# A change to a kernel

A Trainium2 kernel in Tile. Each change is traced through the code before it is run; then its result is given, and at the end why.

## The inputs

From the reference program:

~~~python
D_MODEL = 2048
BATCH = 1
SEQ = 256
DEPTH = 1
N_META = 16
HEAD_DIM = 64
RWKV_HEADS = 16
RWKV_WIDTH = RWKV_HEADS * HEAD_DIM
FOX_HEADS = 16
FOX_WIDTH = FOX_HEADS * HEAD_DIM
DECAY_LORA = 96
AAA_LORA = 96
GATE_LORA = 256
D_FF = -(-8 * D_MODEL // (3 * 256)) * 256
Q_BLOCK = 128
RMS_EPS = 1e-6
GN_EPS = 64e-5
ATTN_SCALE = HEAD_DIM ** -0.5
RWKV_SPLITS = (RWKV_WIDTH, 2 * RWKV_WIDTH, 3 * RWKV_WIDTH,
               3 * RWKV_WIDTH + DECAY_LORA, 3 * RWKV_WIDTH + DECAY_LORA + AAA_LORA)
RWKV_COLS = 3 * RWKV_WIDTH + DECAY_LORA + AAA_LORA + GATE_LORA
FOX_SPLITS = (FOX_WIDTH, 2 * FOX_WIDTH, 3 * FOX_WIDTH)
FOX_COLS = 3 * FOX_WIDTH + FOX_HEADS
N_IN = RWKV_COLS + FOX_COLS + 2 * D_MODEL
kernel_name = 'hybrid_rwkv7_fox_meta_gated_block'
F32 = jnp.float32
_drawn_inputs = setup_inputs
def setup_inputs(seed: int = 0) -> dict:
    key = jax.random.key(seed)
    ks = jax.random.split(key, 24)
    nrm = lambda k, shape, scale: jax.random.normal(k, shape, F32) * scale
    Dp = DEPTH
    return {
        'x': nrm(ks[0], (BATCH, SEQ, D_MODEL), 1.0),
        'meta_tokens': nrm(ks[1], (N_META, D_MODEL), 1.0),
        'norm1_g': 1.0 + nrm(ks[2], (Dp, D_MODEL), 0.05),
        'w_in': nrm(ks[3], (Dp, D_MODEL, N_IN), D_MODEL ** -0.5),
        'rwkv_mu': jax.random.uniform(ks[4], (Dp, RWKV_COLS), F32, 0.0, 1.0),
        'rwkv_w0': jax.random.uniform(ks[5], (Dp, RWKV_WIDTH), F32, -5.0, -1.0),
        'rwkv_w2': nrm(ks[6], (Dp, DECAY_LORA, RWKV_WIDTH), 0.5 * DECAY_LORA ** -0.5),
        'rwkv_a0': nrm(ks[7], (Dp, RWKV_WIDTH), 0.1),
        'rwkv_a2': nrm(ks[8], (Dp, AAA_LORA, RWKV_WIDTH), 0.5 * AAA_LORA ** -0.5),
        'rwkv_g2': nrm(ks[9], (Dp, GATE_LORA, RWKV_WIDTH), GATE_LORA ** -0.5),
        'rwkv_k_k': 0.85 + nrm(ks[10], (Dp, RWKV_WIDTH), 0.05),
        'rwkv_k_a': 1.0 + nrm(ks[11], (Dp, RWKV_WIDTH), 0.05),
        'rwkv_r_k': nrm(ks[12], (Dp, RWKV_HEADS, HEAD_DIM), 0.1),
        'rwkv_gn_w': 1.0 + nrm(ks[13], (Dp, RWKV_WIDTH), 0.05),
        'rwkv_gn_b': nrm(ks[14], (Dp, RWKV_WIDTH), 0.01),
        'fox_q_norm_g': 1.0 + nrm(ks[15], (Dp, HEAD_DIM), 0.05),
        'fox_k_norm_g': 1.0 + nrm(ks[16], (Dp, HEAD_DIM), 0.05),
        'fox_f_bias': jax.random.uniform(ks[17], (Dp, FOX_HEADS), F32, 1.0, 4.0),
        'w_branch_a': nrm(ks[18], (Dp, RWKV_WIDTH, D_MODEL), RWKV_WIDTH ** -0.5),
        'w_branch_b': nrm(ks[19], (Dp, FOX_WIDTH, D_MODEL), FOX_WIDTH ** -0.5),
        'w_o': nrm(ks[20], (Dp, D_MODEL, D_MODEL), D_MODEL ** -0.5),
        'norm2_g': 1.0 + nrm(ks[21], (Dp, D_MODEL), 0.05),
        'w_gate_up': nrm(ks[22], (Dp, D_MODEL, 2 * D_FF), D_MODEL ** -0.5),
        'w_down': nrm(ks[23], (Dp, D_FF, D_MODEL), D_FF ** -0.5),
    }
def setup_inputs(seed=0):
    import zlib
    import numpy as np
    out = dict(_drawn_inputs(seed))
    spreads = {}
    factors = {'rwkv_w2': 6.449,
     'rwkv_a0': 4.238,
     'rwkv_k_k': 21.54,
     'rwkv_k_a': 3.464,
     'rwkv_gn_w': 3.502,
     'rwkv_gn_b': 28.693,
     'fox_q_norm_g': 7.979,
     'fox_k_norm_g': 5.95}
    for name, (base, spread) in spreads.items():
        noise = np.random.default_rng([zlib.crc32(name.encode()), seed]).standard_normal(out[name].shape)
        drawn = base * np.exp(spread * noise) if base else spread * noise
        out[name] = __import__('jax').numpy.asarray(drawn.astype(out[name].dtype))
    for name, factor in factors.items():
        out[name] = (out[name] * factor).astype(out[name].dtype)
    return out
~~~

## The kernel

This version passes the check below. Parts that the changes do not touch are left out, as marked.

~~~python
import math
from contextlib import ExitStack
import concourse.bass as bass
import concourse.tile as tile
from concourse import mybir
from concourse._compat import with_exitstack
from concourse.masks import make_identity
F32 = mybir.dt.float32
F32R = mybir.dt.float32r
I32 = mybir.dt.int32
AF = mybir.ActivationFunctionType
ALU = mybir.AluOpType
AX = mybir.AxisListType
PSUM = bass.MemoryType.PSUM
DRAM = bass.MemoryType.DRAM
P = 128
D = 2048
NMETA = 16
T = 256
L = NMETA + T
HD = 64
MR = HD + NMETA
W = 1024
DFF = 5632
RMS_EPS = 1e-6
GN_EPS = 64e-5
KAPPA = math.exp(-0.5)
NEG = -1.0e30
R1, R2 = 0.703952253, 2.38924456
ROOT = 0.375 * R1
KT = D // P
C_FOX = 3520
C_FL = 6592
C_GATE = 6608
COLS = {}
NCOL = 0
for _n, _k in (("n1", 16), ("mu", 24), ("mu_w", 1), ("mu_a", 1), ("mu_g", 2), ("w0", 8), ("a0", 8), ("k_k", 8),
               ("k_a", 8), ("r_k", 8), ("gn_w", 8), ("gn_b", 8), ("q_g", 1), ("k_g", 1), ("n2", 16)):
    COLS[_n] = NCOL
    NCOL += _k
NLO = 464
RAWB = 3
WB = 3
ZB = 6
MB = 4
EB = 8
GATEB = 3
PSM = 4
LANES = 112
BETWEEN = 2
MIX = 0.47
HOP = 3050
PREP = 5200
LANE = 24000
GAP = 250
LERP = 2800
BIAS = 7000
STEP = 1000
NORM = 4200
SUMS = 2000
X_RS = 1400
X_SPREAD = 1400
X_V = 1900
X_SC = 1600
X_EXP = 1100
X_DIV = 2600
X_PT = 1400
Y_SQ = 1400
Y_SPREAD = 3300
Y_KK = 2900
Y_DECAY = 1400
Y_AB = 4400
Y_MAT = 2900
Y_NEXT = 2300
Y_BONUS = 1200
Y_TRBK = 1400
Y_TRV = 1100
Y_TR0 = 1600
Y_RHS = 1400
Y_U = 1400
Y_XT = 1400
Y_QT = 1200
Y_GN = 1400
FORGET = 14000
SCALES = 2500
@with_exitstack
def hybrid_block(ctx, tc, A, out, dbg=None):
    nc = tc.nc
    dbg = dbg or {}
    x = A["x"][0]
    w_in = A["w_in"][0]
    def dump(name, ap):
        if name in dbg:
            nc.sync.dma_start(dbg[name], ap)
    cp = ctx.enter_context(tc.tile_pool(name="cp", bufs=1))
    wp = ctx.enter_context(tc.tile_pool(name="wp", bufs=1))
    psm = ctx.enter_context(tc.tile_pool(name="psm", bufs=PSM, space=PSUM))
    psa = ctx.enter_context(tc.tile_pool(name="psa", bufs=8 - PSM, space=PSUM))
    dp = ctx.enter_context(tc.tile_pool(name="dp", bufs=1, space=DRAM))
    def main_ps(name):
        return psm.tile([P, 512], F32, tag="main", name=name)
    def aux_ps(name):
        return psa.tile([P, 512], F32, tag="aux", name=name)
    ident = cp.tile([P, P], F32, tag="ident", name="ident")
    make_identity(nc, ident)
    bones = cp.tile([P, P], F32R, tag="bones", name="bones")
    bsum = cp.tile([P, 2], F32, tag="bsum", name="bsum")
    nc.gpsimd.memset(bsum, 0.0)
    mup = cp.tile([P, P], F32, tag="mup", name="mup")
    cmask = cp.tile([P, P], F32, tag="cmask", name="cmask")
# ... lines 111 to 113 left out
    for h in range(2):
        rows = slice(h * HD, (h + 1) * HD)
        nc.gpsimd.memset(bsum[rows, h:h + 1], 1.0)
        nc.gpsimd.memset(mup[rows, :], 1.0)
        for i, op in enumerate((ALU.is_gt, ALU.is_ge)):
            v = mup[rows, i * HD:(i + 1) * HD]
            nc.gpsimd.affine_select(out=v, in_=v, compare_op=op, fill=0.0, base=0,
# ... lines 121 to 123 left out
    lunit = cp.tile([LANES, 11, 32], F32, tag="lunit", name="lunit")
# ... lines 125 to 134 left out
    scanm = cp.tile([P, L], F32, tag="scanm", name="scanm")
# ... lines 136 to 138 left out
    ones = cp.tile([P, 1], F32, tag="ones", name="ones")
    nc.gpsimd.memset(ones, 1.0)
    allones = cp.tile([P, P], F32R, tag="allones", name="allones")
    nc.gpsimd.tensor_copy(allones, ones.to_broadcast([P, P]))
    xp_pool = tc.tile_pool(name="xp", bufs=1, reuse_waits="tile")
    xp = xp_pool.__enter__()
    xhl = xp.tile([P, KT, 2, L], F32R, tag="xhl", name="xhl")
    xh, xl = xhl[:, :, 0, :], xhl[:, :, 1, :]
    rsb = xp.tile([P, L], F32, tag="rsb", name="rsb")
    lo_pool = tc.tile_pool(name="lo", bufs=1, reuse_waits="tile")
    lo = lo_pool.__enter__()
    y_pool = tc.tile_pool(name="yp", bufs=1, side="right", reuse_waits="tile")
    yp = y_pool.__enter__()
    ya = yp.tile([P, 8, T], F32, tag="ya", name="ya")
    yb = yp.tile([P, 8, T], F32, tag="yb", name="yb")
    fx_pool = tc.tile_pool(name="fx", bufs=1, side="right", reuse_waits="tile")
    fx = fx_pool.__enter__()
    rw_pool = tc.tile_pool(name="rw", bufs=1, side="right", reuse_waits="tile")
    rw = rw_pool.__enter__()
    def et(name):
        return rw.tile([P, 2, L], F32, tag="e", name=name, bufs=EB)
    def ot(name):
        return rw.tile([P, 2, T], F32, tag="o", name=name, bufs=3)
    def mt(name):
        return rw.tile([P, 8, HD], F32, tag="m", name=name, bufs=MB)
    def st_(name):
        return rw.tile([P, 2, HD], F32, tag="s", name=name, bufs=6)
    def nkt(name):
        return rw.tile([P, 2, 8, 2 * HD], F32, tag="nk", name=name, bufs=1)
    def bst(tag, name):
        return rw.tile([P, 2, 8, HD], F32, tag=tag, name=name, bufs=1)
    def s2t(name):
        return rw.tile([P, 2, 2, HD], F32, tag="s2", name=name, bufs=4)
    def zt_(name):
        return rw.tile([P, 274], F32, tag="z", name=name, bufs=ZB)
    vcol = cp.tile([P, NCOL], F32, tag="vcol", name="vcol")
    qk8 = cp.tile([P, 1], F32, tag="qk8", name="qk8")
    def vc(name, i=0):
        c = COLS[name] + i
        return vcol[:, c:c + 1]
    xs = {}
    def xload(i):
        xs[i] = et(f"xs{i}")
        nc.sync.dma_start(xs[i], A["hT"][:, 2 * i:2 * i + 2, :])
    raw0 = wp.tile([P, 1024], F32, tag="raw", name="raw", bufs=RAWB)
    xs[0] = et("xs0")
    nc.sync.dma_start(raw0[:, :NLO], A["lora"][0][:, :NLO])
    nc.scalar.dma_start(xs[0][:, 0], A["hT"][:, 0])
    nc.sync.dma_start(raw0[:, NLO:2 * NLO], A["lora"][0][:, NLO:])
    nc.scalar.dma_start(vcol, A["cols"])
    nc.sync.dma_start(xs[0][:, 1], A["hT"][:, 1])
    xload(1)
    rs1 = cp.tile([P, 3], F32, tag="rs1", name="rs1")
    eps1 = cp.tile([P, 3], F32, tag="eps1", name="eps1")
    xsum = fx.tile([P, 2, L], F32, tag="bias", name="xsum", bufs=1)
    def xsplit(i, m):
        k, src = 2 * i + m, xs[i][:, m, :]
        nc.scalar.activation(xh[:, k, :], src, AF.Copy, scale=vc("n1", k))
        nc.vector.scalar_tensor_tensor(xl[:, k, :], src, vc("n1", k), xh[:, k, :].bitcast(F32),
                                       op0=ALU.mult, op1=ALU.subtract)
    def squares(i):
        if i == 0:
            nc.scalar.activation(xsum, xs[i], AF.Square)
            return
        nc.scalar.activation(xs[i], xs[i], AF.Square)
        nc.vector.tensor_tensor(xsum, xsum, xs[i], op=ALU.add)
    def rsqrt_steps(pool, y, x, shape, tag):
        t = shape if pool is None else pool.tile(shape, F32, tag=tag, name=tag)
        nc.vector.tensor_scalar(y.bitcast(I32), x.bitcast(I32), -0.5, 1595932665.0, op0=ALU.mult, op1=ALU.add)
        nc.vector.tensor_tensor(t, y, y, op=ALU.mult)
        nc.vector.scalar_tensor_tensor(t, x, -1.0, t, op0=ALU.mult, op1=ALU.mult)
        nc.vector.scalar_tensor_tensor(y, t, R2, y, op0=ALU.add, op1=ALU.mult)
        yield STEP
        nc.vector.tensor_tensor(t, y, y, op=ALU.mult)
        nc.vector.scalar_tensor_tensor(t, x, -R1 * R1, t, op0=ALU.mult, op1=ALU.mult)
        nc.vector.scalar_tensor_tensor(t, t, 10.0 / 3.0, t, op0=ALU.add, op1=ALU.mult)
        nc.vector.tensor_scalar(t, t, ROOT, 5.0 * ROOT, op0=ALU.mult, op1=ALU.add)
        nc.vector.tensor_tensor(y, t, y, op=ALU.mult)
        yield STEP
    def rsqrt_small(*args):
        for _ in rsqrt_steps(*args):
            pass
    def rstd1():
        parts = [et(f"{n}1").bitcast(F32R) for n in ("xqh", "xql")]
        split(*parts, xsum)
        def back():
            ps = aux_ps("rms1")[:, :L]
            for i in range(4):
                nc.tensor.matmul(ps, allones, parts[i % 2][:, i // 2, :], start=i == 0, stop=i == 3)
            ms = zt_("ms1")[:, :L]
            nc.vector.tensor_scalar(ms, ps, 1.0 / D, RMS_EPS, op0=ALU.mult, op1=ALU.add)
            rt = zt_("rt1")[:, :L]
            rsqrt_small(None, rsb, ms, rt, None)
        return back
    order = tc.manual_schedule(engines={nc.tensor.engine, nc.vector.engine, nc.scalar.engine})
    order.__enter__()
    zw = yb.rearrange("p g t -> p (g t)")[:, :P]
    nc.vector.memset(zw, 0.0)
    pz = aux_ps("warmup")[:, :P]
    for i in range(7):
        nc.tensor.matmul(pz, zw, zw, start=True, stop=True)
    def wload(parts, n, between=None):
        raw = wp.tile([P, 1024], F32, tag="raw", name="raw", bufs=RAWB)
        wh = wp.tile([P, 1024], F32R, tag="wh", name="wh", bufs=WB)
        wl = wp.tile([P, 1024], F32R, tag="wl", name="wl", bufs=WB)
        res = []
        for prow, c0, shape, srcs in parts:
            size = 1
            for d in shape:
                size *= d
            names = " ".join(f"d{i}" for i in range(len(shape)))
            kw = {f"d{i}": d for i, d in enumerate(shape)}
            def v(t):
                return t[:prow, c0:c0 + size].rearrange(f"p ({names}) -> p {names}", **kw)
            for sel, src in srcs:
                nc.sync.dma_start(v(raw)[sel], src)
            if between is not None:
                between(len(res))
            cs_ = slice(c0, c0 + size)
            nc.scalar.activation(wh[:prow, cs_], raw[:prow, cs_], AF.Copy)
            nc.vector.tensor_tensor(wl[:prow, cs_], raw[:prow, cs_], wh[:prow, cs_].bitcast(F32), op=ALU.subtract)
            res.append((v(wh), v(wl)))
        return res
    ALL = slice(None)
    def kblock(ap):
        return ap.rearrange("(k p) c -> p k c", p=P)
    def mm3(ps, wh, wl, ah, al, first, last):
        nc.tensor.matmul(ps, wh, ah, start=first, stop=False)
        nc.tensor.matmul(ps, wh, al, start=False, stop=False)
        nc.tensor.matmul(ps, wl, ah, start=False, stop=last)
    pending = []
    streams = []
    clock = [0.0, 0.0, 0.0]
    def spawn(gen, delay):
        streams.append([clock[0] + delay, gen])
    def stage(st):
        try:
            st[0] = clock[0] + (next(st[1]) or HOP)
        except StopIteration:
            streams.remove(st)
    def pe_mm(out_, lhsT, rhs, start, stop, skip=False):
        clock[2] += 4 * max(lhsT.shape[-1], rhs.free_size()) / 2.4
        nc.tensor.matmul(out_, lhsT, rhs, start=start, stop=stop, skip_group_check=skip)
    def pe_tr(out_, in_, ident_):
        clock[2] += P / 2.4
        nc.tensor.transpose(out_, in_, ident_)
    def slot(ns):
        clock[0] += ns
        if clock[0] < clock[1]:
            return
        due = [st for st in streams if st[0] <= clock[0]]
        if due:
            clock[2] = 0.0
            stage(min(due, key=lambda st: st[0]))
            clock[1] = clock[0] + max(GAP, MIX * clock[2])
    def finish_job():
        if pending:
            pending.pop()()
    def run(jobs):
        for load, mul in jobs:
            w = load()
            finish_job()
            pending.append(lambda w=w, mul=mul: mul(w))
    def drain():
        finish_job()
        while streams:
            stage(min(streams, key=lambda st: st[0]))
    def mm2(ps, wh, wl, act, first, last):
        if last:
            nc.tensor.matmul(ps[:, :T], wl, act[:, 0, :], start=False, stop=False)
        nc.tensor.matmul(ps.rearrange("p (a t) -> p a t", a=2), wh, act, start=first, stop=last)
        if not last:
            nc.tensor.matmul(ps[:, :T], wl, act[:, 0, :], start=False, stop=False)
    def halves(dst, ps):
        nc.scalar.activation(dst, ps[:, :T], AF.Copy)
        nc.vector.tensor_tensor(dst, dst, ps[:, T:], op=ALU.add)
    def cm_jobs(wap, nk, act, n0, n, post, alloc=main_ps, name="cm", two=True):
        box = []
        cols = wap.shape[1]
        nm, kb = cols // P, 1024 // cols
        def mk(q):
            def load():
                return wload([(P, 0, [kb, cols], [((ALL,), kblock(wap[q * kb * P:(q + 1) * kb * P, :]))])], 1024)
            def mul(w):
                (wh, wl), = w
                if q == 0:
                    box.extend(alloc(f"{name}_{m}") for m in range(nm))
                for m in range(nm):
                    ms = slice(m * P, (m + 1) * P)
                    for k in range(kb):
                        kt = q * kb + k
                        a = act[:, kt, :, n0:n0 + n]
                        if n == T and two:
                            mm2(box[m], wh[:, k, ms], wl[:, k, ms], a, kt == 0, kt == nk - 1)
                        else:
                            mm3(box[m][:, :n], wh[:, k, ms], wl[:, k, ms], a[:, 0], a[:, 1], kt == 0, kt == nk - 1)
                        slot(3 * n / 2.4)
# ... lines 336 to 339 left out
    def lerp(ps, rows, mucol, dst, full, later=None):
        z = zt_("z")
        d = zt_("zd")
        if full:
            nc.gpsimd.memset(z[:rows, 0:1], 0.0)
            nc.vector.tensor_tensor(z[:rows, 1:1 + L], ps[:rows, :L], rsb[:rows], op=ALU.mult)
            pr, cu, n = z[:rows, 0:L], z[:rows, 1:1 + L], L
        else:
            nc.vector.tensor_tensor(z[:rows, 0:T + 2], ps[:rows, :T + 2], rsb[:rows, NMETA - 2:], op=ALU.mult)
            pr, cu, n = z[:rows, 1:T + 1], z[:rows, 2:T + 2], T
        if later is None:
            nc.vector.tensor_tensor(d[:rows, :n], pr, cu, op=ALU.subtract)
        else:
            nc.gpsimd.tensor_tensor(d[:rows, :n], pr, cu, op=ALU.subtract)
        def finish():
            nc.vector.scalar_tensor_tensor(dst, d[:rows, :n], mucol, cu, op0=ALU.mult, op1=ALU.add)
            if later is not None:
                later.append(1)
            return
            yield
        if later is None:
            next(finish(), None)
        else:
            spawn(finish(), LERP)
    def split(hi, lo_, src):
        nc.scalar.activation(hi, src, AF.Copy)
        nc.vector.tensor_tensor(lo_, src, hi.bitcast(F32), op=ALU.subtract)
    twh = lo.tile([96, L], F32R, tag="twh", name="twh")
    twl = lo.tile([96, L], F32R, tag="twl", name="twl")
    adh = lo.tile([96, L], F32R, tag="adh", name="adh")
    adl = lo.tile([96, L], F32R, tag="adl", name="adl")
    sgh = lo.tile([P, 2, T], F32R, tag="sgh", name="sgh")
    sgl = lo.tile([P, 2, T], F32R, tag="sgl", name="sgl")
    flr = slice(96, 112)
    fl = et("fl")[:, 0, :]
    ncd = dp.tile([16, L], F32, tag="ncd", name="ncd")
    cq = cp.tile([P, 2, 16], F32, tag="cq", name="cq")
    rsk = cp.tile([P, 3], F32, tag="rsk", name="rsk")
    gate_done = []
    def lora_jobs():
        box = []
        def mk(q):
            def load():
                raw = raw0 if q == 0 else wp.tile([P, 1024], F32, tag="raw", name="raw", bufs=RAWB)
                wh = wp.tile([P, 1024], F32R, tag="wh", name="wh", bufs=WB)
                wl = wp.tile([P, 1024], F32R, tag="wl", name="wl", bufs=WB)
                if q > 0:
                    nc.sync.dma_start(raw[:, :2 * NLO], A["lora"][q])
                if 0 < q < 7:
                    xload(q + 1)
                for k in range(2):
# ... lines 391 to 394 left out
                    if q > 0 or k > 0:
                        nc.scalar.activation(wh[:, cs], raw[:, cs], AF.Copy)
                    nc.vector.tensor_tensor(wl[:, cs], raw[:, cs], wh[:, cs].bitcast(F32), op=ALU.subtract)
                squares(q)
                return [t[:, :2 * NLO].rearrange("p (k c) -> p k c", k=2) for t in (wh, wl)]
            def mul(w):
                if q == 0:
                    box.extend((main_ps if i < 2 else aux_ps)(f"lo{i}") for i in range(4))
                pw, pa, pg0, pg1 = box[:4]
                wh, wl = w
                outs = ((pw, 0, 96, 0, L), (pa, 96, 112, 0, L), (pg0, 208, P, 14, T + 2), (pg1, 208 + P, P, 14, T + 2))
                for k in range(2):
                    kt = q * 2 + k
                    if q == 0:
                        for i, (w_, x_) in enumerate(((wh, xh), (wh, xl), (wl, xh))):
                            for ps, c0, m, n0, n in outs:
                                nc.tensor.matmul(ps[:m, :n], w_[:, k, c0:c0 + m], x_[:, kt, n0:n0 + n],
                                                 start=kt == 0 and i == 0, stop=False)
                        continue
                    for ps, c0, m, n0, n in outs:
                        mm3(ps[:m, :n], wh[:, k, c0:c0 + m], wl[:, k, c0:c0 + m],
                            xh[:, kt, n0:n0 + n], xl[:, kt, n0:n0 + n], False, kt == KT - 1)
                if q == 6:
                    box.append(rstd1())
                if q == 7:
                    nc.vector.tensor_scalar(qk8, vc("q_g"), vc("k_g"), HD ** -0.5, op0=ALU.mult, op1=ALU.mult)
                    spawn(token_scales(*box), SCALES)
            return load, mul
        return [mk(q) for q in range(8)]
    def token_scales(pw, pa, pg0, pg1, back):
        back()
        lora_post(pw, pa, pg0, pg1)
        spawn(forget_gate(), FORGET)
        return
        yield
# ... lines 430 to 474 left out
    def tiles(n):
        return [(n - T, P), (n - P, P)] + ([(0, NMETA)] if n > T else [])
    def head_sums(dst, sqs, n, name):
        ps = aux_ps(name)
        if n > T:
            nc.gpsimd.memset(dst, 1.0)
        for i, (t0, w) in enumerate(tiles(n)):
            for m in range(2):
                c = 4 * i + 2 * m
                pe_mm(ps[:w, c:c + 2], sqs[m][:, t0:t0 + w], bsum, start=True, stop=True)
        return [(dst[:w, 4 * i:4 * i + 4], ps[:w, 4 * i:4 * i + 4]) for i, (_, w) in enumerate(tiles(n))]
    def spread(rs, m, n, name):
        tl = tiles(n)
        ex = et(name).rearrange("p m t -> p (m t)")[:, :3 * P].rearrange("p (i c) -> p i c", c=P)
        nc.scalar.activation(ex[:, :len(tl), :].rearrange("p i (h d) -> p i h d", h=2),
                             rs.rearrange("p (i m h) -> p i m h", m=2, h=2)[:, :, m, :].unsqueeze(3).to_broadcast(
                                 [P, len(tl), 2, HD]), AF.Copy)
        def back():
            ps = aux_ps(name)[:, :n]
            for i, (t0, w) in enumerate(tl):
                pe_tr(ps[:, t0:t0 + w], ex[:w, i, :], ident[:w, :w])
            return ps
        return back
    def rwkv_jobs(g):
# ... lines 499 to 503 left out
        def post(nm, off, full):
            def f(pss):
                for m in range(2):
                    mc = vc("mu", off // P + g * 2 + m)
                    dst = box[nm]
                    lerp(pss[m], P, mc, dst[:, m, :] if full else dst[:, m, :T], full, box["done"])
            return f
        for nm, off, full in (("k", 1024, True), ("v", 2048, True), ("r", 0, False)):
            n0, n = (0, L) if full else (14, T + 2)
            jobs += cm_jobs(w_in[:, off + c0:off + c0 + 256], KT, xhl, n0, n, post(nm, off, full), name=f"{nm}{g}")
        def load():
            cs_ = slice(c0, c0 + 256)
            return wload([(96, 0, [2, 256], [((ALL, 0), A["rwkv_w2"][0][:, cs_]), ((ALL, 1), A["rwkv_a2"][0][:, cs_])]),
                          (P, 512, [2, 256], [((ALL,), kblock(A["rwkv_g2"][0][:, cs_]))])], 1024)
        def mul(w):
# ... lines 519 to 526 left out
            for nm, i, dh, dl, bname in (("sig", 0, twh, twl, "w0"), ("aa", 1, adh, adl, "a0")):
                dst = box[nm] = et(f"{nm}{g}")
                for m in range(2):
                    ms = slice(m * P, (m + 1) * P)
                    ps = (aux_ps if i == 0 else main_ps)(f"{nm}{g}{m}")[:, :L]
                    mm3(ps, uh[:, i, ms], ul[:, i, ms], dh, dl, True, True)
                    nc.scalar.activation(dst[:, m, :], ps, AF.Sigmoid, bias=vc(bname, 2 * g + m))
            spawn(rwkv_bg(g, box), HOP)
        jobs.append((load, mul))
        return jobs
    def hb(h):
        return slice(h * HD, (h + 1) * HD)
    def tok(c):
        return slice(0, HD) if c < 0 else slice(NMETA + c * HD, NMETA + (c + 1) * HD)
    def bcast(ap, n):
        return ap.unsqueeze(1).to_broadcast([P, n, ap.shape[1]])
    def rwkv_bg(g, box):
        kr, vr, rr, sg_, ag, gg = (box[n] for n in ("k", "v", "r", "sig", "aa", "gg"))
        rr = rr[:, :, :T]
        vi = lambda n, m: vc(n, 2 * g + m)
        while len(box["done"]) < 6:
            yield GAP
# ... lines 549 to 554 left out
        for m in range(2):
            nc.scalar.activation(kk[:, m, :], kr[:, m, :], AF.Copy, scale=vi("k_k", m))
        nc.scalar.activation(sq, kk, AF.Square)
        yield Y_SQ
        kn_ = rw.tile([P, 12], F32, tag="kn", name=f"kn{g}", bufs=2)
        kr_ = rw.tile([P, 12], F32, tag="kn", name=f"kr{g}", bufs=2)
# ... lines 561 to 573 left out
        nc.vector.tensor_tensor(ex, cs, sg_, op=ALU.subtract)
        nc.scalar.activation(ex, ex, AF.Exp, scale=-KAPPA)
        nc.scalar.activation(dd, cs, AF.Exp, scale=-KAPPA)
        nc.scalar.activation(cs, cs, AF.Exp, scale=KAPPA)
        di = cs
        yield Y_DECAY
        ar = rw.tile([P, 2, 2, L], F32, tag="ar", name=f"ar{g}", bufs=1)
        nc.vector.scalar_tensor_tensor(ar[:, 0], kk, -1.0, ex, op0=ALU.mult, op1=ALU.mult)
        nc.vector.tensor_tensor(kk, kk, ag, op=ALU.mult)
        bk = rw.tile([P, 2, 4, 2, HD], F32, tag="bk", name=f"bk{g}", bufs=1)
        bk0 = s2t(f"bk0{g}")
        nc.gpsimd.memset(bk0, 0.0)
        def scaled(i, src):
            body = lambda t: t[:, :, NMETA:].rearrange("p m (c t) -> p m c t", t=HD)
            nc.vector.tensor_tensor(bk[:, :, :, i, :], body(src), body(di), op=ALU.mult)
            nc.vector.tensor_tensor(bk0[:, :, i, 0:NMETA], src[:, :, 0:NMETA], di[:, :, 0:NMETA], op=ALU.mult)
        scaled(0, kk)
        nc.vector.tensor_tensor(ar[:, 1, :, NMETA:], rr, dd[:, :, NMETA:], op=ALU.mult)
        dc = rw.tile([P, 2, 4], F32, tag="dc", name=f"dc{g}", bufs=2)
# ... lines 593 to 599 left out
        split(*parts, sq[:, :, :T])
        yield Y_AB
        NK = nkt(f"NK{g}")
        NK0 = s2t(f"NK0{g}")
# ... lines 604 to 623 left out
        d1 = dp.tile([36, 32, 32], F32, tag="d1", name=f"d1{g}", bufs=2)
        d2 = dp.tile([32, 33, 32], F32, tag="d2", name=f"d2{g}", bufs=2)
        d3 = dp.tile([4, 16, 32], F32, tag="d3", name=f"d3{g}", bufs=2)
        ln = rw.tile([LANES, 32, 32], F32, tag="ln", name=f"ln{g}", bufs=1)
# ... lines 628 to 638 left out
        N12 = rw.tile([P, 8, 32], F32, tag="n12", name=f"N12{g}", bufs=1)
# ... lines 640 to 647 left out
        for m in range(2):
            ps = aux_ps(f"bs{g}{m}")[:, :T]
            for i, part in enumerate(parts):
                clock[2] += T / 2.4
                nc.tensor.matmul(ps, bones, part[:, m, :], start=i == 0, stop=i == 1)
            nc.vector.tensor_tensor(bo[:, m, :], ps, vr[:, m, NMETA:], op=ALU.mult)
            nc.gpsimd.tensor_scalar(bo[:, m, :], bo[:, m, :], vi("gn_b", m), None, op0=ALU.add)
        yield Y_BONUS
        BK, SV = (bst(t, f"{t}{g}") for t in ("bt", "sv"))
# ... lines 657 to 659 left out
        for m in range(2):
# ... lines 661 to 663 left out
            nc.scalar.activation(BK[:, :, 4 * m:4 * m + 4, :].rearrange("p h c d -> p c h d"),
                                 ps.rearrange("p (c h d) -> p c h d", h=2, d=HD), AF.Copy)
            yield Y_TRBK
        ps = aux_ps(f"trv{g}")
# ... lines 668 to 671 left out
        for cc in range(2):
            nc.scalar.activation(SV[HD:, :, cc::2, :].rearrange("p h i d -> p i h d"),
                                 ps[hb(cc), :].rearrange("p (i h d) -> p i h d", h=2, d=HD), AF.Copy)
        yield Y_TRV
        ps = aux_ps(f"tr0{g}")
        for m in range(2):
            pe_tr(ps[:, m * P:(m + 1) * P], bk0[:, m].rearrange("p x t -> p (x t)"), ident)
            pe_tr(ps[:NMETA, (2 + m) * P:(3 + m) * P], vr[:, m, 0:NMETA], ident)
        nc.scalar.activation(BK0.rearrange("p h m d -> p m h d"),
                             ps[:, 0:2 * P].rearrange("p (m h d) -> p m h d", h=2, d=HD), AF.Copy)
        nc.scalar.activation(SV0[HD:HD + NMETA].rearrange("p h m d -> p m h d"),
                             ps[:NMETA, 2 * P:].rearrange("p (m h d) -> p m h d", h=2, d=HD), AF.Copy)
        yield Y_TR0
        lx = rw.tile([LANES, 11, 32], F32, tag="lx", name=f"lx{g}", bufs=1)
        lt = mt(f"lt{g}").rearrange("p i v -> p (i v)")[:LANES, :352].rearrange("p (i t) -> p i t", t=32)
        X, X0 = mt(f"X{g}"), st_(f"X0{g}")
        nc.gpsimd.memset(X, 0.0)
        nc.gpsimd.memset(X0, 0.0)
        nc.gpsimd.tensor_copy(lx, lunit)
        for s_ in range(31):
            n, w = s_ // 3 + 1, 31 - s_
            tv, xv = lt[:, 0:n, s_ + 1:], lx[:, 0:n, s_ + 1:]
            nc.vector.tensor_tensor(tv, lx[:, 0:n, s_:s_ + 1].to_broadcast([LANES, n, w]),
                                ln[:, s_:s_ + 1, s_ + 1:].to_broadcast([LANES, n, w]), op=ALU.mult)
            nc.vector.tensor_tensor(xv, xv, tv, op=ALU.add)
            if s_ % 4 == 3:
                yield STEP
        for j in range(3):
            n = 11 if j < 2 else 10
            nc.sync.dma_start(d2[:, j:j + 3 * n - 2:3, :], lx[32 * j:32 * j + 32, :n])
        for j in range(4):
            nc.sync.dma_start(d3[:, j::4, :], lx[96 + 4 * j:100 + 4 * j, :4])
        d2v = d2.rearrange("(h i q) r t -> h q r i t", h=2, q=2)
        for h in range(2):
            for q in range(2):
                nc.sync.dma_start(X[h * HD + 32 * q:h * HD + 32 * q + 32, :, 32 * q:32 * q + 32], d2v[h, q, :32])
            nc.sync.dma_start(X0[h * HD:h * HD + 16, :, 0:32], d3.rearrange("(h m) r t -> h r m t", h=2)[h])
        yield LANE
        pv2 = lambda ps: ps[:, :2 * HD].rearrange("p (m v) -> p m v", v=HD)
        mh = [(m, h) for m in range(2) for h in range(2)]
        def step(c, S, BK, SV, NK, X, Y):
            last, first = c == 3, c < 0
            nt = NMETA if first else HD
            ii = lambda m: m if first else m * 4 + c
            mine = slice(0, 2) if first else slice(c, c + 5, 4)
            S0 = S[-1]
            ps = aux_ps(f"rhs{g}{c}")
            for m, h in mh:
                pe_mm(ps[hb(h), m * HD:(m + 1) * HD], NK[:, h, ii(m), 0:HD], SV[:, h, ii(m), :],
                                 start=True, stop=True)
            R = st_(f"R{g}{c}")
            nc.scalar.activation(R, pv2(ps), AF.Copy)
            yield Y_RHS
            ps = aux_ps(f"u{g}{c}")
# ... lines 726 to 745 left out
            if not last:
                S2 = st_(f"S{g}{c}")
                dcb = dc[:, :, c + 1:c + 2].to_broadcast([P, 2, HD])
                src = pv2(ps)
                if not first:
                    Sa = st_(f"Sa{g}{c}")
                    nc.vector.tensor_tensor(Sa, src, S0, op=ALU.add)
                    src = Sa
                for h in range(2):
                    nc.vector.tensor_tensor(SVm[0:HD, h, c + 1:c + 6:4, :], src[hb(h)], dcb[hb(h)], op=ALU.mult)
                nc.vector.tensor_tensor(S2, src, dcb, op=ALU.mult)
                S.append(S2)
            if not first:
                nc.scalar.activation(Y.rearrange("p (m c) v -> p m c v", m=2)[:, :, c, :], pv2(psy), AF.Copy)
            yield HOP
        S = [None]
        SVm = SV
        meta_steps = step(-1, S, BK0, SV0, NK0, X0, None)
        XT = rw.tile([P, 8, 32], F32, tag="xt", name=f"XT{g}", bufs=1)
        QT = rw.tile([P, 8, 32], F32, tag="qt", name=f"QT{g}", bufs=1)
# ... lines 766 to 773 left out
        for h in range(2):
            nc.scalar.activation(QT[dn(h)].rearrange("p i s -> p (i s)"), ps[dn(h), 0:256], AF.Copy)
        next(meta_steps)
        yield Y_QT
# ... lines 778 to 781 left out
        for h in range(2):
            nc.scalar.activation(X[up(h), :, 32:64], ps[up(h), 0:256].rearrange("p (i t) -> p i t", t=32), AF.Copy)
        yield from meta_steps
        Y = mt(f"Y{g}")
        for c in range(4):
            yield from step(c, S, BK, SV, NK, X, Y)
        s1 = rw.tile([P, 8], F32, tag="g8", name=f"s1{g}", bufs=4)
        s2 = rw.tile([P, 8], F32, tag="g8", name=f"s2{g}", bufs=4)
        nc.vector.tensor_reduce(s1, Y, axis=AX.X, op=ALU.add)
        nc.vector.tensor_scalar(s1, s1, 1.0 / HD, None, op0=ALU.mult)
        nc.vector.tensor_tensor(Y, Y, s1.unsqueeze(2).to_broadcast([P, 8, HD]), op=ALU.subtract)
        ysq = mt(f"ysq{g}")
        nc.scalar.activation(ysq, Y, AF.Square)
        yield Y_GN
        nc.vector.tensor_reduce(s2, ysq, axis=AX.X, op=ALU.add)
        nc.vector.tensor_scalar(s1, s2, 1.0 / HD, GN_EPS, op0=ALU.mult, op1=ALU.add)
        yield from rsqrt_steps(rw, s2, s1, [P, 8], "gt")
# ... lines 799 to 804 left out
        for cc in range(2):
            for h in range(2):
                dst = yg[hb(h)].rearrange("p m (e f t) -> p m e f t", f=2, t=HD)[:, :, :, cc, :]
                src = ps[hb(cc), :].rearrange("p (m e h t) -> p m e h t", m=2, e=2, h=2)[:, :, :, h, :]
                if h == cc:
                    nc.scalar.activation(dst, src, AF.Copy)
                else:
                    nc.vector.tensor_copy(dst, src)
        for m in range(2):
            nc.vector.scalar_tensor_tensor(yg[:, m, :], yg[:, m, :], vi("gn_w", m), bo[:, m, :],
# ... lines 815 to 817 left out
    sc_t = {(h, t): fx.tile([P, L], F32, tag=f"s{h}{t}", name=f"s{h}{t}") for h in range(2) for t in range(2)}
    vm = fx.tile([P, 256], F32, tag="vm", name="vm")
    pM = fx.tile([P, 2, 32], F32, tag="pM", name="pM")
# ... lines 821 to 824 left out
    def fox_jobs(g):
        c0 = C_FOX + g * 256
        qn = fx.tile([P, 2, T], F32, tag="qn", name=f"qn{g}", bufs=2)
        kn = fx.tile([P, 2, L], F32, tag="kn", name=f"kn{g}", bufs=2)
        vv = fx.tile([P, 2, L], F32, tag="vv", name=f"vv{g}", bufs=1)
        jobs = []
        ready = []
        hs = fx.tile([P, 20], F32, tag="hs", name=f"hs{g}", bufs=4)
        hr = fx.tile([P, 20], F32, tag="hs", name=f"hr{g}", bufs=4)
        done = []
        def sums(sqs, dst, n):
            c = slice(0, 8) if dst is qn else slice(8, 20)
            for i, (d, ps) in enumerate(head_sums(hs[:, c], sqs, n, f"fss{g}{n}")):
                nc.vector.tensor_scalar(d, ps, 1.0 / HD, eps1[:d.shape[0], i:i + 1], op0=ALU.mult, op1=ALU.add)
            done.append(1)
            return
            yield
        def norms():
            while len(done) < 2:
                yield
            yield from rsqrt_steps(fx, hr, hs, [P, 20], "ht")
            yield X_RS
            nc.vector.tensor_tensor(hs[:, 0:8], hs[:, 0:8], hr[:, 0:8], op=ALU.mult)
            backs = [spread(hr[:, 8:20], m, L, f"fx{g}{m}") for m in range(2)]
            yield X_SPREAD
            for m in range(2):
                nc.vector.tensor_tensor(kn[:, m, :], kn[:, m, :], backs[m](), op=ALU.mult)
            yield
            ready.append(1)
        def post(dst, n):
            def f(pss):
                sqs = []
                for m in range(2):
                    ps = pss[m]
                    if dst is vv:
                        nc.scalar.activation(dst[:, m, :], ps[:, :n], AF.Copy)
                        continue
                    sq = fx.tile([P, L], F32, tag="sqf", name=f"sqf{g}", bufs=3)
                    if dst is qn:
                        halves(dst[:, m, :], ps)
                        nc.scalar.activation(sq[:, :n], dst[:, m, :], AF.Square)
                    else:
                        nc.scalar.activation(sq[:, :n], ps[:, :n], AF.Square)
                        nc.scalar.activation(dst[:, m, :], ps[:, :n], AF.Copy, scale=qk8)
                    sqs.append(sq)
                if dst is vv:
                    spawn(fox_bg(g, qn, kn, vv, hs, hr, ready), HOP)
                else:
                    spawn(sums(sqs, dst, n), SUMS)
                    if dst is kn:
# ... lines 875 to 879 left out
    def fox_bg(g, qn, kn, vv, hs, hr, ready):
        vt = fx.tile([P, 2, 256], F32, tag="vt", name=f"vt{g}", bufs=1)
# ... lines 882 to 888 left out
        for t in range(2):
            nc.scalar.activation(vt[:, t, :], pv_[:, t * 256:(t + 1) * 256], AF.Copy, scale=rsk[:, t:t + 1])
        nc.vector.tensor_scalar(vm[:NMETA], pvm[:NMETA, :256], rsk[:NMETA, 2:3], None, op0=ALU.mult)
        yield
# ... lines 893 to 898 left out
        for m in range(2):
            bias = fx.tile([P, 2, L], F32, tag="bias", name=f"bias{g}{m}", bufs=1)
            b1 = fx.tile([P, 2, NMETA + P], F32, tag="b1", name=f"b1{g}{m}", bufs=1)
# ... lines 902 to 910 left out
            sums = fx.tile([P, 4], F32, tag="sums", name=f"sums{g}{m}", bufs=2)
# ... lines 912 to 918 left out
            for t in range(2):
                n = nq[t]
                for h in range(2):
                    s = sc_t[h, t]
                    nm = fx.tile([P, 1], F32, tag="nm", name=f"nm{g}{m}{h}{t}", bufs=4)
# ... lines 924 to 939 left out
            for h in range(2):
# ... lines 941 to 944 left out
                pT = fx.tile([P, 416], F32, tag="pT", name=f"pT{g}{m}{h}", bufs=2)
# ... lines 946 to 962 left out
    with tc.manual_schedule(engines={nc.scalar.engine, nc.vector.engine}):
        warm = cp.tile([P, 1], F32, tag="warm", name="warm")
# ... lines 965 to 970 left out
    zgd = dp.tile([8, P, 2, 2, T], F32, tag="zgd", name="zgd")
    def gate_tile(j):
        if j not in gates:
            gates[j] = gt.tile([P, 2, 2, T], F32, tag="gate", name=f"gate{j}", bufs=GATEB)
        return gates[j]
    def gate_jobs():
        j, b = todo.pop(0)
        def post(pss):
            for m in range(2):
                if gt is None:
                    z = zt_("zg")[:, :T]
                    halves(z, pss[m])
                    nc.scalar.dma_start(zgd[j, :, b, m, :], z)
                    spilled.add((j, b))
                else:
                    halves(gate_tile(j)[:, b, m, :], pss[m])
        col = C_GATE + b * D + j * 256
        return cm_jobs(w_in[:, col:col + 256], KT, xhl, NMETA, T, post, name=f"zg{b}{j}")
    for g in range(4):
        run(rwkv_jobs(g))
        run(fox_jobs(g))
        for _ in range(BETWEEN if g < 3 else 0):
            run(gate_jobs())
    while len(todo) > 1:
# ... lines 995 to 1000 left out
    gt_pool = tc.tile_pool(name="gt", bufs=1, reuse_waits="tile")
    gt = gt_pool.__enter__()
    ys_pool = tc.tile_pool(name="ys", bufs=1, side="right", reuse_waits="tile")
    ys = ys_pool.__enter__()
    yas = ys.tile([P, 8, 2, T], F32R, tag="yas", name="yas")
    ybs = ys.tile([P, 8, 2, T], F32R, tag="ybs", name="ybs")
    mg_pool = tc.tile_pool(name="mg", bufs=1, side="right", reuse_waits="tile")
    mgp = mg_pool.__enter__()
    mgh = mgp.tile([P, KT, T], F32R, tag="mgh", name="mgh")
    mgl = mgp.tile([P, KT, T], F32R, tag="mgl", name="mgl")
    def split_group(g):
        for dst, src in ((yas, ya), (ybs, yb)):
            gs = slice(2 * g, 2 * g + 2)
            split(dst[:, gs, 0], dst[:, gs, 1], src[:, gs])
    def branch_jobs(j):
        tl = gate_tile(j)
# ... lines 1017 to 1020 left out
        def post(b):
            def f(pss):
                if b == 0:
                    tf = tl.rearrange("p b m t -> p (b m) t")
                    nc.vector.tensor_tensor(tf, tf, bcast(rsb[:, NMETA:], 4), op=ALU.mult)
                    nc.scalar.activation(tl, tl, AF.Sigmoid)
                for m in range(2):
                    nc.vector.tensor_tensor(tl[:, b, m, :], pss[m][:, :T], tl[:, b, m, :], op=ALU.mult)
                if b == 1:
                    nc.vector.tensor_tensor(tl[:, 0], tl[:, 0], tl[:, 1], op=ALU.add)
                    split(mgh[:, 2 * j:2 * j + 2, :], mgl[:, 2 * j:2 * j + 2, :], tl[:, 0])
            return f
        for b, (wn, act) in enumerate((("w_branch_a", yas), ("w_branch_b", ybs))):
            jobs += cm_jobs(A[wn][0][:, j * 256:(j + 1) * 256], 8, act, 0, T, post(b),
                            alloc=aux_ps, name=f"br{b}{j}", two=False)
        return jobs
    ahead = gate_jobs()
    for g, job in enumerate(ahead):
        run([job])
        split_group(g)
    for j in range(8):
        run(branch_jobs(j))
    finish_job()
    order.__exit__(None, None, None)
    gt_pool.__exit__(None, None, None)
    lo_pool.__exit__(None, None, None)
    xp_pool.__exit__(None, None, None)
    hp_pool = tc.tile_pool(name="hp", bufs=1, reuse_waits="tile")
    hp = hp_pool.__enter__()
    hh = hp.tile([P, 2, D], F32, tag="hh", name="hh")
    hts = hp.tile([P, KT, 2, L], F32R, tag="hts", name="hts")
    ss2 = hp.tile([P, 2, 4], F32, tag="ss2", name="ss2")
    rs2 = hp.tile([P, 2], F32, tag="rs2", name="rs2")
    rsb2 = hp.tile([P, T], F32, tag="rsb2", name="rsb2")
    def tm_jobs(wap, nk, ah, al, post, name):
        box = []
        def mk(q):
            def load():
                return wload([(P, 0, [2, 512], [((ALL,), kblock(wap[q * 256:(q + 1) * 256, :]))])], 1024)
            def mul(w):
# ... lines 1061 to 1064 left out
                for k, t in ((0, 0), (1, 0), (0, 1), (1, 1)):
                    kt = q * 2 + k
                    ts_ = slice(t * P, (t + 1) * P)
                    first, last = kt == 0, kt == nk - 1
                    nc.tensor.matmul(box[t], ah[:, kt, ts_], wh[:, k, :], start=first, stop=False)
                    nc.tensor.matmul(box[t], al[:, kt, ts_], wh[:, k, :], start=False, stop=False)
                    nc.tensor.matmul(box[t], ah[:, kt, ts_], wl[:, k, :], start=False, stop=last)
                    if end and k == 1:
                        post(t, box[t])
            return load, mul
        return [mk(q) for q in range(nk // 2)]
    for j in range(4):
        js = slice(j * 512, (j + 1) * 512)
        nc.sync.dma_start(hh[:, :, js], x[:, js].rearrange("(t p) c -> p t c", p=P))
        def post(t, ps, j=j, js=js):
            nc.vector.tensor_tensor(hh[:, t, js], ps, hh[:, t, js], op=ALU.add)
            jk = hp.tile([P, 512], F32, tag="jk", name=f"jk{j}{t}", bufs=2)
            nc.scalar.activation(jk, hh[:, t, js], AF.Square, accum_out=ss2[:, t, j:j + 1])
            if t == 0:
                return
            for k in range(4 * j, 4 * j + 4):
                pt = aux_ps(f"hT{k}")[:, :T]
                for t in range(2):
                    nc.tensor.transpose(pt[:, t * P:(t + 1) * P], hh[:, t, k * P:(k + 1) * P], ident)
                tmp = hp.tile([P, T], F32, tag="htmp", name=f"htmp{k}", bufs=3)
                nc.vector.tensor_scalar(tmp, pt, vc("n2", k), None, op0=ALU.mult)
                split(hts[:, k, 0, NMETA:], hts[:, k, 1, NMETA:], tmp)
        run(tm_jobs(A["w_o"][0][:, js], KT, mgh, mgl, post, f"wo{j}"))
    finish_job()
    nc.vector.tensor_reduce(rs2, ss2, axis=AX.X, op=ALU.add)
    ms2 = hp.tile([P, 2], F32, tag="ms2", name="ms2")
    nc.vector.tensor_scalar(ms2, rs2, 1.0 / D, RMS_EPS, op0=ALU.mult, op1=ALU.add)
    rsqrt_small(hp, rs2, ms2, [P, 2], "rst2")
    prb = aux_ps("prb")[:, :T]
    for t in range(2):
        ob = hp.tile([P, P], F32, tag="ob", name=f"ob{t}", bufs=2)
        nc.vector.tensor_copy(ob, rs2[:, t:t + 1].to_broadcast([P, P]))
        nc.tensor.transpose(prb[:, t * P:(t + 1) * P], ob, ident)
    nc.vector.tensor_copy(rsb2, prb)
    dump("hh", hh)
# ... lines 1105 to 1107 left out
    ap_pool = tc.tile_pool(name="ap", bufs=1, side="right", reuse_waits="tile")
    acp = ap_pool.__enter__()
    NF = DFF // P
    ach = acp.tile([P, NF, T], F32R, tag="ach", name="ach")
    acl = acp.tile([P, NF, T], F32R, tag="acl", name="acl")
    wgu = A["w_gate_up"][0]
    for j in range(DFF // 512):
        gs = [hp.tile([P, T], F32, tag="ga", name=f"ga{j}{m}", bufs=8) for m in range(4)]
        def post_gate(pss, gs=gs):
            for g, ps in zip(gs, pss):
                halves(g, ps)
                nc.vector.tensor_tensor(g, g, rsb2, op=ALU.mult)
                nc.scalar.activation(g, g, AF.Silu)
        def post_up(pss, gs=gs, j=j):
            for m, (g, ps) in enumerate(zip(gs, pss)):
                ub = hp.tile([P, T], F32, tag="ub", name=f"ub{j}{m}", bufs=2)
                halves(ub, ps)
                nc.vector.tensor_tensor(ub, ub, rsb2, op=ALU.mult)
                nc.vector.tensor_tensor(ub, ub, g, op=ALU.mult)
                split(ach[:, 4 * j + m, :], acl[:, 4 * j + m, :], ub)
# ... lines 1128 to 1132 left out
        def post(t, ps, js=js):
            nc.vector.tensor_tensor(hh[:, t, js], ps, hh[:, t, js], op=ALU.add)
            nc.sync.dma_start(out[0][t * P:(t + 1) * P, js], hh[:, t, js])
# ... lines 1136 to 1139 left out
_INS = ['x', 'w_in', 'rwkv_w2', 'rwkv_a2', 'rwkv_g2', 'w_branch_a', 'w_branch_b', 'w_o', 'w_gate_up', 'w_down']
def _laid_out(inputs):
    import numpy as np
    a = {n: np.asarray(v) for n, v in inputs.items()}
    h = np.concatenate([a["meta_tokens"], a["x"][0]], axis=0)
    hT = h.T.reshape(KT, P, L).transpose(1, 0, 2)
    w = a["w_in"][0]
    lora = np.concatenate([w[:, 3072:3264], w[:, C_FL:C_FL + 16], w[:, 3264:3520]], axis=1)
    lora = lora.reshape(KT // 2, 2, P, NLO).transpose(0, 2, 1, 3).reshape(KT // 2, P, 2 * NLO)
    cols = np.zeros((P, NCOL), np.float32)
    def put(name, v):
        c = COLS[name]
        if v.shape[0] > P:
            cols[:, c:c + v.shape[0] // P] = v.reshape(-1, P).T
        else:
            cols[:v.shape[0], c] = v
    mu = a["rwkv_mu"][0]
    put("n1", a["norm1_g"][0])
    put("mu", mu[0:3072])
    put("mu_w", mu[3072:3168])
    put("mu_a", np.concatenate([mu[3168:3264], a["fox_f_bias"][0]]))
    put("mu_g", mu[3264:3520])
    for name in ("w0", "a0", "k_k", "k_a", "gn_w", "gn_b"):
        put(name, a["rwkv_" + name][0])
    put("r_k", a["rwkv_r_k"][0].reshape(-1))
    for name in ("q", "k"):
        put(name + "_g", np.concatenate([a[f"fox_{name}_norm_g"][0]] * 2))
    put("n2", a["norm2_g"][0])
    return {"hT": hT, "lora": lora, "cols": cols}
def kernel(**inputs):
    import numpy as _np
    import concourse.bacc as _bacc
    import concourse.tile as _tile
    from concourse import mybir as _mybir
    from concourse.bass_utils import run_bass_kernel_spmd as _run
    nc = _bacc.Bacc("TRN2", target_bir_lowering=False, num_devices=1)
    arrays, aps = {}, {}
    laid = _laid_out(inputs)
    for name in _INS + list(laid):
        a = _np.ascontiguousarray(laid[name] if name in laid else inputs[name])
        arrays[f"in_{name}_dram"] = a
        aps[name] = nc.dram_tensor(f"in_{name}_dram", a.shape, _mybir.dt.from_np(a.dtype), kind="ExternalInput").ap()
    out = nc.dram_tensor("out_0_dram", (1, T, D), _mybir.dt.float32, kind="ExternalOutput").ap()
    with _tile.TileContext(nc) as tc:
        hybrid_block(tc, aps, out)
    r = _run(nc, [arrays], core_ids=[0])
    return r.results[0]["out_0_dram"]
~~~

## The check

Each version is built for the chip and then run in the instruction-level simulator with its race detector on. The run must end, and the outputs must be finite and agree with the reference within bounds. A version can fail by a data race, a semaphore race, a deadlock, NaN or inf, wrong values, a read of memory that it has not written, or a refusal by the build. The simulator fills memory that was never written with NaN and refuses most reads of bytes that still belong to an earlier tile. Tile gives a tile its slot at its first write; tiles of one tag take their slots in the order in which the code first writes them, while other ready work may be reordered; a deadlock over slots is found when the kernel is built.

## Change 1, to the kernel above

~~~diff
--- before.py
+++ after.py
@@ -181,9 +181,10 @@
         xs[i] = et(f"xs{i}")
         nc.sync.dma_start(xs[i], A["hT"][:, 2 * i:2 * i + 2, :])
     raw0 = wp.tile([P, 1024], F32, tag="raw", name="raw", bufs=RAWB)
+    x0 = zt_("x0")[:, :L + 1]
     xs[0] = et("xs0")
     nc.sync.dma_start(raw0[:, :NLO], A["lora"][0][:, :NLO])
-    nc.scalar.dma_start(xs[0][:, 0], A["hT"][:, 0])
+    nc.scalar.dma_start(x0, A["hT0"])
     nc.sync.dma_start(raw0[:, NLO:2 * NLO], A["lora"][0][:, NLO:])
     nc.scalar.dma_start(vcol, A["cols"])
     nc.sync.dma_start(xs[0][:, 1], A["hT"][:, 1])
@@ -192,13 +193,15 @@
     eps1 = cp.tile([P, 3], F32, tag="eps1", name="eps1")
     xsum = fx.tile([P, 2, L], F32, tag="bias", name="xsum", bufs=1)
     def xsplit(i, m):
-        k, src = 2 * i + m, xs[i][:, m, :]
-        nc.scalar.activation(xh[:, k, :], src, AF.Copy, scale=vc("n1", k))
-        nc.vector.scalar_tensor_tensor(xl[:, k, :], src, vc("n1", k), xh[:, k, :].bitcast(F32),
+        k = 2 * i + m
+        src, sc = (xs[i][:, m, :], vc("n1", k)) if k > 0 else (x0[:, :L], x0[:, L:])
+        nc.scalar.activation(xh[:, k, :], src, AF.Copy, scale=sc)
+        nc.vector.scalar_tensor_tensor(xl[:, k, :], src, sc, xh[:, k, :].bitcast(F32),
                                        op0=ALU.mult, op1=ALU.subtract)
     def squares(i):
         if i == 0:
-            nc.scalar.activation(xsum, xs[i], AF.Square)
+            for m, src in enumerate((x0[:, :L], xs[0][:, 1, :])):
+                nc.scalar.activation(xsum[:, m, :], src, AF.Square)
             return
         nc.scalar.activation(xs[i], xs[i], AF.Square)
         nc.vector.tensor_tensor(xsum, xsum, xs[i], op=ALU.add)
@@ -230,7 +233,7 @@
             rt = zt_("rt1")[:, :L]
             rsqrt_small(None, rsb, ms, rt, None)
         return back
-    order = tc.manual_schedule(engines={nc.tensor.engine, nc.vector.engine, nc.scalar.engine})
+    order = tc.manual_schedule(engines={nc.tensor.engine})
     order.__enter__()
     zw = yb.rearrange("p g t -> p (g t)")[:, :P]
     nc.vector.memset(zw, 0.0)
@@ -1165,7 +1168,8 @@
     for name in ("q", "k"):
         put(name + "_g", np.concatenate([a[f"fox_{name}_norm_g"][0]] * 2))
     put("n2", a["norm2_g"][0])
-    return {"hT": hT, "lora": lora, "cols": cols}
+    hT0 = np.concatenate([hT[:, 0], a["norm1_g"][0][:P, None]], axis=1)
+    return {"hT0": hT0, "hT": hT, "lora": lora, "cols": cols}
 def kernel(**inputs):
     import numpy as _np
     import concourse.bacc as _bacc
~~~

### Trace

1. The diff, hunk by hunk.
   - Hunk 1 adds `x0 = zt_("x0")[:, :L + 1]`, a tile of tag "z" in pool `rw`. It also replaces the ACT-queue load of `xs[0][:, 0]` by `nc.scalar.dma_start(x0, A["hT0"])`.
   - Hunk 2 makes `xsplit` take source and scale for k = 0 from `x0[:, :L]` and `x0[:, L:]`, and makes `squares(0)` two ACTIVATEs into `xsum[:, m, :]`.
   - Hunk 3 cuts the outer `manual_schedule` engines from tensor, vector and scalar to tensor alone.
   - Hunk 4 builds `hT0` on the host and adds it to the returned dict.

2. Is `hT0` declared and of the right shape? `hT = h.T.reshape(KT, P, L).transpose(1, 0, 2)` is (128, 16, 272), so `hT[:, 0]` is (128, 272). `a["norm1_g"][0][:P, None]` is (128, 1). The concatenation on axis 1 gives (128, 273). `kernel` loops over `_INS + list(laid)`, so `aps["hT0"]` exists, and both parts are float32. The destination `x0` is `[:, :273]` of a `[P, 274]` tile: 128 x 273 on both sides, in bounds.

3. Are the contents of column 272 the scale used before? `put("n1", a["norm1_g"][0])` stores `v.reshape(-1, P).T`, so column 0 of "n1" holds entries 0 to 127, one per partition. `norm1_g[0][:P]` is the same vector, and `vc("n1", 0)` equals `x0[:, 272:273]` value for value. For k = 1 and above, `xs[i][:, m, :]` and `vc("n1", k)` remain.

4. Operand legality. `scale=sc` with `sc` of shape [128, 1], fp32 in SBUF, is a per-partition pointer operand, which ACTIVATE takes; before it was the same kind of slice of `vcol`. In `scalar_tensor_tensor` the scalar is again [P, 1] fp32 and both tensor inputs start at partition 0. The byte offset 272 x 4 = 1088 is a multiple of 4. No two inputs start in different quadrants.

5. Who now writes `xs[0][:, 0]`, and does anything read it? The load that filled it is gone; only `nc.sync.dma_start(xs[0][:, 1], ...)` writes this tile. Readers: `xsplit(0, 0)` has k = 0 and takes `x0`. `xsplit(0, 1)` has k = 1 and takes `xs[0][:, 1, :]`. `squares(0)` iterates over `(x0[:, :L], xs[0][:, 1, :])`, then returns before the whole-tile `AF.Square`. `squares(1)` and `squares(7)` use `xs[1]` and `xs[7]`, each filled whole by `xload`. Lines 391 to 394 of `lora_jobs` are left out and may name a source; the printed accesses go through the two rewritten helpers. No printed line reads the unwritten half.

6. Is `xsum` still written whole? Trip m = 0 writes `xsum[:, 0, :]` from 272 columns of `x0`; trip m = 1 writes `xsum[:, 1, :]` from `xs[0][:, 1, :]`. Together they cover [P, 2, 272]. `squares(1)` then adds all of `xsum` and `xs[1]`, reading bytes both ACTIVATEs wrote. Tile orders that DVE read after both writes by its access history, whatever the schedule on ACT.

7. Does `x0` crowd tag "z"? The tag has ZB = 6 slots of 274 fp32, so no space is added. `x0` is created first and is first written by its DMA before any other "z" tile. Its readers are `xsplit(0, 0)` and `squares(0)`, both of job q = 0. The next printed "z" tiles are `ms1` and `rt1` in `back()`, run by `token_scales` after q = 7, then the `z`/`zd` pairs of `lerp`. Five slots are free at `ms1` even if `x0` were still held, and none of `x0`'s readers depends on those tiles. No cycle arises here.

8. Tag "e" order: `xs[0]` is still first written before `xs[1]`, only now by the sync-queue load of half 1. Eight `xs` tiles fill EB = 8; `xqh1`, `xql1` and later ones wait for releases as before. Dropping one access only shortens what `xs[0]` must wait for.

9. Hunk 3: can freeing ACT and DVE form a slot deadlock? Take the earliest instruction in code order not yet issued. Everything before it in code has issued, so its data dependencies are met. If it is a first write, the slot it needs belongs to an earlier tile of the tag, since tiles of one tag are first written in code order and a later tile cannot have taken it. That slot stays held only if an access of the earlier tile lies further down the code. For an ACT, DVE or PE access that would block the version where those three queues ran in code order, and that one passes. Accesses on GpSimd and the sync DMA queue were outside the old engine set too, and keep their freedom. Code order thus stays a valid progress path, and PE order, still forced, agrees with it.

10. Does PSUM accumulation suffer? By the Trainium skill's PSUM page, `first_mm` clears written bits over bank x quadrants, and VectorE and ScalarE accesses neither set nor clear them. All matmuls and transposes inside `order` remain in the order traced, since the tensor engine is still in its set. Evacuations may move, but each depends on the matmuls it reads, and Tile serializes two engines on one bank within a tensor. Two live PSUM tiles do not share a bank. This removes a bank conflict as a result of the reordering.

11. Could a reordered ACT or DVE pair lose a hidden order? The in-place chains, such as `rsqrt_steps` on `t` and `y` or `halves` on `dst`, are read-after-write and write-after-read pairs through named tiles, so they carry tracked edges. The DRAM pieces `ncd`, `zgd`, `d1`, `d2` and `d3` are Tile pool tiles, tracked likewise. The Python `clock` and `spawn` machinery only fixes the order of tracing; `box["done"]` gates tracing, not run time. The printed lines show no DVE accumulator state carried between instructions outside access patterns; in the printed lines `accum_out` appears only after `order.__exit__`.

12. The nested block `tc.manual_schedule(engines={nc.scalar.engine, nc.vector.engine})` was a subset of the outer set and is now disjoint from it. Its visible body creates `warm`; lines 965 to 970 are left out. Fixing ACT and DVE order there is again code order, so step 9 covers it. What remains uncertain is how the builder treats nested sets.

13. Activation functions may now interleave differently (`Sigmoid`, `Exp`, `Square`). By the ScalarE page, the compiler back end puts a table load before every activation that needs one, so this costs time rather than values.

14. Weighing: the host layout, shapes and scale agree, and no printed reader touches the unfilled half of `xs[0]`. The riskiest new access is the read of `x0[:, L:]` as scale, closed by the 273-column `nc.scalar.dma_start(x0, A["hT0"])` matched to `hT0`. The wider risk is a slot cycle from freeing ACT and DVE, which the code-order argument of step 9 closes. The forecast is that the version passes, with a deadlock at build the most likely alternative.

Verdict before the run: it passes the check (chance of passing: 83 in 100).

### Result

The version passed the check. It also gave the right result on a Trainium2 chip.

## Why change 1 passed

A near version deadlocked:

~~~text
DeadlockException: Deadlock detected!
Tile bias31_6965 (needed by I-6967, InstDMACopy from kernel.py::904) is waiting for a slot of tag 'bias' of pool 'fx' (bufs=1); all of that tag's slots are held by bias30_6671.
Tile bo3_6528 (needed by I-6532, InstTensorTensor from kernel.py::654) is waiting for a slot of tag 'o' of pool 'rw' (bufs=3); all of that tag's slots are held by bo2_4906, gg2_4203, gg3_5866.
Tile fx31_6575 (needed by I-6576, InstMatmult from kernel.py::285) is waiting for a slot of tag 'aux' of pool 'psa' (bufs=4); all of that tag's slots are held by bs30_6529, bs31_6534, fx30_6570, yT2_6542.
[cut]
~~~

From that version to this one (the hunks that bear on the fault; 3 others are left out):

~~~diff
--- before.py
+++ after.py
@@ -52,10 +52,9 @@
 HOP = 3050
 PREP = 5200
-LANE = 11000
+LANE = 24000
 GAP = 250
 LERP = 2800
 BIAS = 7000
 STEP = 1000
-INV = 3000
 NORM = 4200
 SUMS = 2000
@@ -71,5 +70,5 @@
 Y_KK = 2900
 Y_DECAY = 1400
-Y_AB = 6500
+Y_AB = 4400
 Y_MAT = 2900
 Y_NEXT = 2300
@@ -232,5 +234,5 @@
             rsqrt_small(None, rsb, ms, rt, None)
         return back
-    order = tc.manual_schedule(engines={nc.tensor.engine, nc.vector.engine, nc.scalar.engine})
+    order = tc.manual_schedule(engines={nc.tensor.engine})
     order.__enter__()
     zw = yb.rearrange("p g t -> p (g t)")[:, :P]
@@ -697,5 +699,5 @@
             nc.vector.tensor_tensor(xv, xv, tv, op=ALU.add)
             if s_ % 4 == 3:
-                yield INV
+                yield STEP
         for j in range(3):
             n = 11 if j < 2 else 10
~~~

The easiest place to break was the 'o' tag (3 slots) in `rwkv_bg`. `bo3` needs a slot that `bo2` or `gg2` still holds. `bo2` is read by the `scalar_tensor_tensor` near the end of group 2, which takes `bo[:, m, :]`.

The near version's message shows that cycle. I-6532, an `InstTensorTensor` on VectorE, waits for `bo3`; `bo2_4906` and `gg2_4203` are held. `yT2_6542` is numbered after I-6532, so group 2's tail was traced later. The near version pins VectorE to traced order, so that tail's VectorE work queues behind I-6532. `bs30` and `bs31`, together with `fx30` and `yT2`, fill the four 'aux' slots and stall `fx31`; `bias31` is likely a further consequence.

The rule comes from the code and message: on a pinned queue, a write waiting for a slot must not precede the read that frees it.

Two differences act on this. Pacing: INV, LANE and Y_AB cost 7 x 3000 + 11000 + 6500 = 38500; now 7 x 1000 + 24000 + 4400 = 35400. The kernel before change 1 had the new pacing with all three engines pinned and passed, so pacing protected it there. `engines={nc.tensor.engine}` additionally lets ready VectorE work overtake such a wait. That line alone with the old pacing was not run.

The trace in hindsight. The forecast was right. Step 9 decided it, by asking whether a waiting first write precedes the access that frees its slot. Its words "that would block the version where those three queues ran in code order" are false: each queue was pinned separately, so a later access on another queue, or behind a Pool or DMA waiter, could still proceed. Code order was therefore not proved a progress path, and 'o', 'aux' and 'bias' were never tested. Step 12's "so step 9 covers it" and step 14's claim that step 9 "closes" the risk of a slot cycle fall with it. The numbers of steps 2, 7 and 8 recount correctly (273 columns, five free slots, eight `xs` tiles). Step 5 rested on left-out lines 391 to 394 and step 12 on unknown nesting; the pass settles both for this build, and the chip run gave the right result.

To carry over. When a change alters which engines `manual_schedule` pins, or the delays that set traced order, check for each small-`bufs` tag whether a waiting first write sits ahead, on a pinned queue, of the read that frees its slot.
